# Sample-state update of the second layer: decay shared out between Activation and Pool, one add per head on the Vector engine, with the PE, Pool and Activation order adjusted

A Trainium2 kernel in raw Bass, reviewed for correctness before it was run.

## The reference

~~~python
import jax, jax.numpy as jnp
from jax import lax
import numpy as np
D_MODEL = 1024
BATCH = 1
SEQ = 2048
DEPTH = 2
DEC_BATCH = 8
DEC_SEQ = 16
PAST_LEN = 128
CHUNK = 64
N_PAST_CHUNKS = 8
PAST_BAND = N_PAST_CHUNKS * CHUNK
BAND = (N_PAST_CHUNKS + 1) * CHUNK
MIX_WIDTH = 3 * D_MODEL // 4
X_WIDTH = D_MODEL // 4
D_INNER = MIX_WIDTH + X_WIDTH
HD_A = 64
H_A = MIX_WIDTH // HD_A
REL_CLIP = 128
DK_B = 128
DV_B = 128
H_B = MIX_WIDTH // DK_B
H_X = 4
HD_X = X_WIDTH // H_X
N_MEM = 256
N_MIXERS = 2
N_A = (DEPTH + 1) // 2
N_B = DEPTH // 2
D_PROJ = 3 * MIX_WIDTH + X_WIDTH + D_INNER
EPS = 1e-6
NEG = -1e30
F32 = jnp.float32
kernel_name = 'hybrid_streaming_encoder_step'
def rmsnorm(x, g):
    x32 = x.astype(F32)
    y = x32 * lax.rsqrt(jnp.mean(x32 * x32, axis=-1, keepdims=True) + EPS)
    return (y * g.astype(F32)).astype(x.dtype)
def heads(t, h, d):
    return t.reshape(*t.shape[:-1], h, d)
def rel_bias_lookup(table, dist):
    idx = jnp.clip(dist, -REL_CLIP, REL_CLIP) + REL_CLIP
    return table[:, idx].astype(F32)
def band_attn_prompt(q, k, v, table):
    b, t = q.shape[:2]
    nc = t // CHUNK
    qc = q.reshape(b, nc, CHUNK, H_A, HD_A)
    pad = ((0, 0), (N_PAST_CHUNKS, 0), (0, 0), (0, 0), (0, 0))
    kp = jnp.pad(k.reshape(b, nc, CHUNK, H_A, HD_A), pad)
    vp = jnp.pad(v.reshape(b, nc, CHUNK, H_A, HD_A), pad)
    kb = jnp.concatenate([kp[:, j:j + nc] for j in range(N_PAST_CHUNKS + 1)], axis=2)
    vb = jnp.concatenate([vp[:, j:j + nc] for j in range(N_PAST_CHUNKS + 1)], axis=2)
    s = jnp.einsum('bcqhd,bckhd->bchqk', qc, kb).astype(F32) * (HD_A ** -0.5)
    dist = PAST_BAND + jnp.arange(CHUNK)[:, None] - jnp.arange(BAND)[None, :]
    s = s + rel_bias_lookup(table, dist)
    valid = (jnp.arange(BAND) // CHUNK)[None, :] >= (N_PAST_CHUNKS - jnp.arange(nc))[:, None]
    s = jnp.where(valid[None, :, None, None, :], s, NEG)
    p = jax.nn.softmax(s, axis=-1).astype(v.dtype)
    o = jnp.einsum('bchqk,bckhd->bcqhd', p, vb)
    return o.reshape(b, t, MIX_WIDTH)
def band_attn_sample(q, k, v, k_cache, v_cache, table):
    b, s_len = q.shape[:2]
    L = k_cache.shape[1]
    kk = jnp.concatenate([k_cache.astype(k.dtype), k], axis=1)
    vv = jnp.concatenate([v_cache.astype(v.dtype), v], axis=1)
    s = jnp.einsum('bqhd,bkhd->bhqk', q, kk).astype(F32) * (HD_A ** -0.5)
    dist = L + jnp.arange(s_len)[:, None] - jnp.arange(L + s_len)[None, :]
    s = s + rel_bias_lookup(table, dist)
    p = jax.nn.softmax(s, axis=-1).astype(v.dtype)
    o = jnp.einsum('bhqk,bkhd->bqhd', p, vv)
    return o.reshape(b, s_len, MIX_WIDTH)
def hgrn2_inputs(a, b, c, lb):
    q = heads(a, H_B, DK_B).astype(F32)
    z = heads(b, H_B, DK_B).astype(F32)
    i = heads(c, H_B, DV_B).astype(F32)
    lbh = lb.reshape(H_B, DK_B)
    log_f = jnp.logaddexp(jnp.log(lbh), jnp.log1p(-lbh) + jax.nn.log_sigmoid(z))
    k = (1.0 - lbh) * jax.nn.sigmoid(-z)
    return q, k, i, log_f
def hgrn2_block(S, q, k, i, log_f):
    t = q.shape[1]
    A = jnp.cumsum(log_f, axis=1)
    causal = jnp.tril(jnp.ones((t, t), dtype=bool))
    diff = A[:, :, None] - A[:, None, :]
    decay = jnp.exp(jnp.where(causal[None, :, :, None, None], diff, -jnp.inf))
    attn = jnp.einsum('bthk,btshk,bshk->bhts', q, decay, k)
    o = jnp.einsum('bhts,bshv->bthv', attn, i) + jnp.einsum('bthk,bhkv->bthv', q * jnp.exp(A), S)
    a_last = A[:, -1]
    S_new = jnp.exp(a_last)[..., None] * S + jnp.einsum('bshk,bshv->bhkv', k * jnp.exp(a_last[:, None] - A), i)
    return S_new, o
def hgrn2_prompt(q, k, i, log_f):
    b, t = q.shape[:2]
    nb = t // CHUNK
    def to_blocks(u):
        return u.reshape(b, nb, CHUNK, *u.shape[2:]).swapaxes(0, 1)
    S0 = jnp.zeros((b, H_B, DK_B, DV_B), F32)
    S, o = lax.scan(lambda S, xs: hgrn2_block(S, *xs), S0,
                    (to_blocks(q), to_blocks(k), to_blocks(i), to_blocks(log_f)))
    return S, o.swapaxes(0, 1).reshape(b, t, H_B, DV_B)
def hgrn2_out(o, g, dtype):
    o = rmsnorm(o, g.reshape(H_B, DV_B))
    return o.reshape(*o.shape[:-2], MIX_WIDTH).astype(dtype)
def mem_kv(mem, g, w):
    kv = rmsnorm(mem, g) @ w
    return heads(kv[..., :X_WIDTH], H_X, HD_X), heads(kv[..., X_WIDTH:], H_X, HD_X)
def cross_attn(q, mk, mv):
    s = jnp.einsum('bthd,bmhd->bhtm', q, mk.astype(q.dtype)).astype(F32) * (HD_X ** -0.5)
    p = jax.nn.softmax(s, axis=-1).astype(q.dtype)
    o = jnp.einsum('bhtm,bmhd->bthd', p, mv.astype(q.dtype))
    return o.reshape(*o.shape[:-2], X_WIDTH)
def in_proj(x, g, w):
    p = rmsnorm(x, g) @ w
    m = MIX_WIDTH
    return (p[..., :m], p[..., m:2 * m], p[..., 2 * m:3 * m],
            heads(p[..., 3 * m:3 * m + X_WIDTH], H_X, HD_X), p[..., 3 * m + X_WIDTH:])
def out_proj(x, mix_o, xq, mk, mv, gate, w):
    y = jnp.concatenate([mix_o, cross_attn(xq, mk, mv)], axis=-1) * jax.nn.silu(gate)
    return x + y @ w
def setup_inputs(seed: int = 0) -> dict:
    key = jax.random.key(seed)
    ks = jax.random.split(key, 18)
    band_len = min(PAST_BAND, PAST_LEN)
    def nrm(k, shape, s=1.0):
        return s * jax.random.normal(k, shape, F32)
    return {
        'x_prompt': nrm(ks[0], (BATCH, SEQ, D_MODEL)),
        'x_sample': nrm(ks[1], (DEC_BATCH, DEC_SEQ, D_MODEL)),
        'cache_a_k': nrm(ks[2], (N_A, DEC_BATCH, band_len, H_A, HD_A)),
        'cache_a_v': nrm(ks[3], (N_A, DEC_BATCH, band_len, H_A, HD_A)),
        'state_b': nrm(ks[4], (N_B, DEC_BATCH, H_B, DK_B, DV_B), 0.3),
        'cache_mem_k': nrm(ks[5], (DEPTH, DEC_BATCH, N_MEM, H_X, HD_X)),
        'cache_mem_v': nrm(ks[6], (DEPTH, DEC_BATCH, N_MEM, H_X, HD_X)),
        'mem_prompt': nrm(ks[7], (BATCH, N_MEM, D_MODEL)),
        'ln_g': 1.0 + nrm(ks[8], (DEPTH, D_MODEL), 0.02),
        'w_in': nrm(ks[9], (DEPTH, D_MODEL, D_PROJ), D_MODEL ** -0.5),
        'w_out': nrm(ks[10], (DEPTH, D_INNER, D_MODEL), D_INNER ** -0.5),
        'rel_bias_table': nrm(ks[11], (N_A, H_A, 2 * REL_CLIP + 1), 0.5),
        'lower_bounds': nrm(ks[12], (N_B, MIX_WIDTH)),
        'hgrn_norm_g': 1.0 + nrm(ks[13], (N_B, MIX_WIDTH), 0.02),
        'mem_norm_g': 1.0 + nrm(ks[14], (DEPTH, D_MODEL), 0.02),
        'w_mem_kv': nrm(ks[15], (DEPTH, D_MODEL, 2 * X_WIDTH), D_MODEL ** -0.5),
        'final_g': 1.0 + nrm(ks[16], (D_MODEL,), 0.02),
    }
def reference(x_prompt, x_sample, cache_a_k, cache_a_v, state_b, cache_mem_k, cache_mem_v, mem_prompt,
              ln_g, w_in, w_out, rel_bias_table, lower_bounds, hgrn_norm_g, mem_norm_g, w_mem_kv, final_g):
    lb_all = jnp.cumsum(jax.nn.softmax(lower_bounds.astype(F32), axis=0), axis=0)
    lb_all = lb_all - lb_all[:1]
    xp, xs = x_prompt, x_sample
    ak_p, av_p, sb_p, mk_pl, mv_pl, ak_s, av_s, sb_s = [], [], [], [], [], [], [], []
    for l in range(DEPTH):
        j = l // N_MIXERS
        mk_p, mv_p = mem_kv(mem_prompt, mem_norm_g[l], w_mem_kv[l])
        a_p, b_p, c_p, xq_p, g_p = in_proj(xp, ln_g[l], w_in[l])
        a_s, b_s, c_s, xq_s, g_s = in_proj(xs, ln_g[l], w_in[l])
        if l % N_MIXERS == 0:
            k_p, v_p = heads(b_p, H_A, HD_A), heads(c_p, H_A, HD_A)
            o_p = band_attn_prompt(heads(a_p, H_A, HD_A), k_p, v_p, rel_bias_table[j])
            k_s, v_s = heads(b_s, H_A, HD_A), heads(c_s, H_A, HD_A)
            o_s = band_attn_sample(heads(a_s, H_A, HD_A), k_s, v_s, cache_a_k[j], cache_a_v[j], rel_bias_table[j])
            keep = min(PAST_BAND, k_p.shape[1])
            ak_p.append(k_p[:, -keep:])
            av_p.append(v_p[:, -keep:])
            ak_s.append(k_s)
            av_s.append(v_s)
        else:
            S_p, o = hgrn2_prompt(*hgrn2_inputs(a_p, b_p, c_p, lb_all[j]))
            o_p = hgrn2_out(o, hgrn_norm_g[j], xp.dtype)
            S_s, o = hgrn2_block(state_b[j].astype(F32), *hgrn2_inputs(a_s, b_s, c_s, lb_all[j]))
            o_s = hgrn2_out(o, hgrn_norm_g[j], xs.dtype)
            sb_p.append(S_p.astype(xp.dtype))
            sb_s.append(S_s.astype(state_b.dtype))
        xp = out_proj(xp, o_p, xq_p, mk_p, mv_p, g_p, w_out[l])
        xs = out_proj(xs, o_s, xq_s, cache_mem_k[l], cache_mem_v[l], g_s, w_out[l])
        mk_pl.append(mk_p)
        mv_pl.append(mv_p)
    y_prompt = rmsnorm(xp, final_g)
    y_sample = rmsnorm(xs, final_g)
    return (y_prompt, y_sample, jnp.stack(ak_p), jnp.stack(av_p), jnp.stack(sb_p), jnp.stack(mk_pl), jnp.stack(mv_pl),
            jnp.stack(ak_s), jnp.stack(av_s), jnp.stack(sb_s))
_drawn_inputs = setup_inputs
def setup_inputs(seed=0):
    import zlib
    import numpy as np
    out = dict(_drawn_inputs(seed))
    spreads = {}
    factors = {'hgrn_norm_g': 6.024, 'mem_norm_g': 2.773, 'final_g': 2.858}
    for name, (base, spread) in spreads.items():
        noise = np.random.default_rng([zlib.crc32(name.encode()), seed]).standard_normal(out[name].shape)
        drawn = base * np.exp(spread * noise) if base else spread * noise
        out[name] = __import__('jax').numpy.asarray(drawn.astype(out[name].dtype))
    for name, factor in factors.items():
        out[name] = (out[name] * factor).astype(out[name].dtype)
    return out
~~~

## The kernel before

This version passed the check below.

Parts that the change does not touch are left out, as marked.

~~~python
from contextlib import ExitStack
import concourse.bass as bass
from concourse import mybir
F32 = mybir.dt.float32
F32R = mybir.dt.float32r
U32 = mybir.dt.uint32
ALU = mybir.AluOpType
ACT = mybir.ActivationFunctionType
AX_X = mybir.AxisListType.X
P = 128
D = 1024
KD = D // P
SEQ = 2048
NT = SEQ // P
TS = NT
NTOK = SEQ + P
SB, SL = 8, 16
MIX = 768
MG = MIX // P
HA, HD = 12, 64
HX = 4
NMEM = 256
XW = HX * HD
NG = (3 * MIX + XW + D) // P
CHUNK = 64
BAND = 640
CLIP = 128
EPS = 1e-6
DEPTH = 2
BIG = 1e30
GQ, GK, GV, GX, GG = 0, MG, 2 * MG, 3 * MG, 3 * MG + 2
HALF, SHALF = 2 * P, P // 2
PASSES, TERMS, WPAIRS = NT // 4, 7, NG // 2
STEPS = TERMS * WPAIRS
ORDER = [0, 1, 2] + list(range(GG // 2, NG // 2)) + list(range(3, GG // 2))
# ... lines 36 to 50 left out
BLOCKS = [(0, 512), (512, 512), (1024, 384), (1408, 384), (1792, 384)]
NBLK = len(BLOCKS)
# ... lines 53 to 70 left out
class Semaphores:
# ... lines 72 to 75 left out
    def __call__(self, name):
        self.held.append(self.ctx.enter_context(self.nc.semaphore(name)))
        return self.held[-1]
    def software(self, name):
        return self._software.enter_context(self.nc.semaphore(name))
# ... lines 81 to 101 left out
class Keep:
# ... lines 103 to 109 left out
    def widen(self, eng, ext, ext_row, h):
        eng.wait_ge(self.s_row, 16)
        eng.dma_start(ext[h:h + 1], ext_row[h:h + 1].unsqueeze(1).to_broadcast([1, P, 768])).then_inc(self.s_ext, 16)
class Early:
    COUNT, TILES = 5, [TS, 0, 1, 2, 3]
# ... lines 115 to 144 left out
class Opening:
    RING = 5
    SWIDE = 2 * P + P
# ... lines 148 to 196 left out
class Sample:
    STEPS = 4
    def __init__(self, sem, sb, far):
# ... lines 200 to 216 left out
        self.s_store2 = [sem(f"pj1_stg{i}") for i in range(2)]
    def two(self, a, width):
        return a.rearrange("p (n two m) -> p n two m", two=2, m=width)
    def product(self, nc, dve):
        dve.wait_ge(self.s_ld, 48)
        nc.vector.tensor_tensor(self.qm[1], self.q, self.f, ALU.mult).then_inc(self.s_q1, 1)
    def step(self, nc, dve, i):
# ... lines 224 to 233 left out
        nc.vector.tensor_tensor(two(self.km[2 * m], m)[:, :, 0], two(self.km[m], m)[:, :, 0],
                                tot[:, :, 1].to_broadcast([P, n, m]), ALU.mult)
        nc.vector.tensor_tensor(self.tm[2 * m].unsqueeze(2), tot[:, :, 0], tot[:, :, 1], ALU.mult).then_inc(self.s_st, 1)
    def carry(self, nc, act, i):
        m, two = 1 << (i - 1), self.two
# ... lines 239 to 243 left out
        nc.scalar.copy(two(self.qm[2 * m], m)[:, :, 0], two(self.qm[m], m)[:, :, 0])
        nc.scalar.copy(two(self.km[2 * m], m)[:, :, 1], two(self.km[m], m)[:, :, 1]).then_inc(self.s_ca, 1)
class Halves:
    SLOTS = TERMS + 2
    SUMS = {0: ((0, 0), (1, 1), ALU.add), 2: ((1, 0), (0, 0), ALU.subtract), 4: ((0, 1), (1, 1), ALU.subtract),
            5: ((0, 0), (0, 1), ALU.add), 6: ((1, 0), (1, 1), ALU.add)}
    PLAIN = {1: (0, 0), 3: (1, 1)}
# ... lines 251 to 278 left out
    MADE = {0: {0: 1, 2: 2, 4: 3, 5: 4, 6: 5}, 1: {0: 1, 6: 2, 2: 3, 5: 4, 4: 5}}
# ... lines 280 to 295 left out
class Terms:
    SUMS = {0: ((0, 0), (1, 1), ALU.add), 1: ((1, 0), (1, 1), ALU.add), 3: ((0, 0), (0, 1), ALU.add),
            5: ((1, 0), (0, 0), ALU.subtract), 6: ((0, 1), (1, 1), ALU.subtract)}
    PLAIN = {2: (1, 1), 4: (0, 0)}
    ON_DVE, ON_POOL = (0, 1, 3), (5, 6)
# ... lines 301 to 332 left out
    def summed(self, eng, c, j):
        if j in self.ON_DVE:
            eng.wait_ge(self.s_dve, len(self.ON_DVE) * c + self.ON_DVE.index(j) + 1)
        else:
            eng.wait_ge(self.s_pool, len(self.ON_POOL) * c + self.ON_POOL.index(j) + 1)
    def freed(self, eng, step):
        old = step - TERMS
# ... lines 340 to 385 left out
class Room:
    WIDE = 2 * (HALF + SHALF)
# ... lines 388 to 402 left out
def hybrid_encoder(nc, x_prompt, x_sample, cache_a_k, cache_a_v, state_b, cache_mem_k, cache_mem_v, mem_prompt,
# ... lines 404 to 407 left out
    with top, nc.allow_non_contiguous_dma(reason="channel vectors onto partitions, and the small bias table"):
        def dram(name, shape):
            return nc.dram_tensor(name, shape, F32, kind="Internal").ap()
        def sb_in(ctx):
            return lambda name, shape, dt=F32: ctx.enter_context(nc.sbuf_tensor(name, shape, dt))
        def sb_far_in(ctx):
            return lambda name, shape, dt=F32: ctx.enter_context(nc.sbuf_tensor(name, shape, dt, side="right"))
        def ps_in(ctx):
            return lambda name, shape, dt=F32: ctx.enter_context(nc.psum_tensor(name, shape, dt))
# ... lines 417 to 510 left out
def begin(nc, sem, sb_in, ps_in, v, x, w, x_of, keep):
# ... lines 512 to 514 left out
    RING, PIECES, PER = 5, 8, 2
    order = ["m0", "m1", TS, 0, 1, 2, 3]
    S_ALL = len(order)
    s_in = [sem(f"bg_in{i}") for i in range(S_ALL)]
    HELD = [0, 1, 2, 3, 0, 1, 0, 1]
# ... lines 520 to 531 left out
    LAST = S_ALL - 1
# ... lines 533 to 538 left out
    with ExitStack() as ctx:
# ... lines 540 to 548 left out
        TP = [[ps(f"bg_tp{i}{h}", [P, 512]) for h in range(2)] for i in range(2)]
        KV = [ps(f"bg_kv{i}", [P, 512]) for i in range(4)]
        with nc.Block() as block:
# ... lines 552 to 601 left out
            def _(act):
# ... lines 603 to 612 left out
                def values(l):
                    act.wait_ge(s_piece, PIECES // DEPTH * (l + 1))
                    for t in range(2):
                        nc.scalar.copy(kv[:, 2 * l + t], KV[2 * l + t][:]).then_inc(s_kvev, 1)
                def keys(l):
                    act.wait_ge(s_kt, l + 1)
# ... lines 619 to 659 left out
            def _(dve):
# ... lines 661 to 685 left out
                for s in range(S_ALL):
# ... lines 687 to 699 left out
                    else:
                        for h in range(2):
# ... lines 702 to 704 left out
                            if order[s] == TS:
                                for i, at in enumerate((0, HALF)):
                                    nc.vector.tensor_tensor(x.raw0[h, i][:, :, at:at + SHALF], turned[:, :, i * SHALF:(i + 1) * SHALF],
                                                            gain.to_broadcast([P, 4, SHALF]), ALU.mult).then_inc(x.s_raw, 1)
                            else:
                                i, at = order[s] // 2, order[s] % 2 * P + (SHALF if order[s] < 2 else 0)
# ... lines 711 to 778 left out
def project(nc, l, sem, ps_in, v, x, w, x_of, proj, keep, room, early, samp, opening):
    ident, g_ln, neg_half = v["ident"], v["g_ln"], v["neg_half"]
    ALL, TILES = PASSES * STEPS, 4 * (PASSES - 1)
# ... lines 782 to 788 left out
    TURNS = [(0, 0), (1, 0), (2, 0), (0, 1), (3, 1), (4, 1), (3, 0), (4, 0), (1, 1), (2, 1)]
    ON_ACT = [(2, 0), (4, 1), (4, 0), (2, 1)]
    LOWS = {5: 1, 6: 3, 8: 0, 10: 2, 12: 4, 13: 5, 14: 6}
    if l:
        x.evacuated = 8
    RAWS, TURNED = x.evacuated, len(TURNS) * l
# ... lines 795 to 802 left out
    COUNT = {plain: 0, gate: 1, forget: 2}
# ... lines 804 to 815 left out
    NOUT, LATER = (3, 13) if l else (2, 11)
    def stored(q):
        return 16 * sum(1 + 2 * (i < WPAIRS) for i in range(q % NOUT, q + 1, NOUT))
    with ExitStack() as ctx:
# ... lines 820 to 834 left out
        TP = ps(f"pj{l}_tp", [P, 512])
        SPACE = [B76[:, 0], B76[:, 1], B1[:], B52[:, 1], B4[:], B52[:, 0], TP[:], B3[:]]
        BANK = [B1[:], B52[:, 1], B4[:], B52[:, 0], B3[:], B76[:, 1], B76[:, 0]]
# ... lines 838 to 856 left out
        with nc.Block() as block:
# ... lines 858 to 935 left out
            def _(pool):
                def load_raw(c):
                    pool.wait_ge(w.s_dve, len(w.ON_DVE) * (c - 1))
                    pool.wait_ge(w.s_pool, len(w.ON_POOL) * (c - 1))
                    if TERMS * (c - 2) < w.whole:
                        pool.wait_ge(w.s_mm, TERMS * (c - 2) + 5)
# ... lines 942 to 975 left out
            def _(act):
# ... lines 977 to 1021 left out
                else:
                    early.left(act, v["s_stx"])
                    for n in range(len(TURNS)):
                        if TURNS[n] in ON_ACT:
                            first_half(n)
                    act.wait_ge(s_rawa, len(ON_ACT))
                    x.high(nc, act, 0, 0)
                    x.high(nc, act, 0, 1)
# ... lines 1030 to 1063 left out
            def _(dve):
# ... lines 1065 to 1082 left out
                def gated(q, row):
# ... lines 1084 to 1086 left out
                    if kind_of(q) == gate:
                        dve.wait_ge(s_sig, n + 1)
                        nc.vector.tensor_tensor(mine, mine, sig[:, row, cols], ALU.mult).then_inc(s_post, 1)
                    else:
                        g = 2 * ORDER[column(q)] + row - GK
                        dve.wait_ge(s_sig, n + 2)
                        nc.vector.tensor_scalar(sig[:, row, cols], sig[:, row, cols], lb1[:, g:g + 1], None, ALU.mult).then_inc(s_post, 1)
                        nc.vector.tensor_scalar(mine, mine, lb1[:, g:g + 1], lb[:, g:g + 1], ALU.mult, ALU.add).then_inc(s_post, 1)
                def first_half(n):
                    i, kh = TURNS[n]
# ... lines 1097 to 1099 left out
                    if i == 0:
                        for h, at in enumerate((0, HALF)):
                            nc.vector.tensor_tensor(x.raw0[kh, h][:, :, at:at + SHALF], turned[:, :, h * SHALF:(h + 1) * SHALF],
                                                    gain.to_broadcast([P, 4, SHALF]), ALU.mult).then_inc(x.s_raw, 1)
                    else:
                        nc.vector.tensor_tensor(x.raw0[kh, (i - 1) // 2][:, :, place_of(i)], turned, gain.to_broadcast([P, 4, P]), ALU.mult
# ... lines 1106 to 1114 left out
                else:
# ... lines 1116 to 1125 left out
                    dve.wait_ge(x.s_raw, 8)
                    dve.wait_ge(s_rawa, len(ON_ACT))
                    x.add(nc, dve, 0, 2)
                    w.add(nc, dve, 3)
# ... lines 1130 to 1181 left out
            def _(pe):
                def turn(i, kh):
# ... lines 1184 to 1186 left out
                    elif l:
                        pe.wait_ge(x.s_raw, RAWS)
                        pe.wait_ge(s_rawa, len(ON_ACT))
                    for k in range(4):
                        at = (4 * kh + k) * P
# ... lines 1192 to 1209 left out
                for step in range(ALL):
# ... lines 1211 to 1219 left out
                    else:
                        if not kept(step):
                            pe.wait_ge(w.s_lo, made(step) - w.whole)
                        if c == (w.whole // TERMS if p == 0 else 0):
                            pe.wait_ge(x.s_lo, TERMS * p + (list(LOWS.values()).index(j) if l and p == 0 else j) + 1)
                    if j == 0 or j == 3:
                        wait(pe, s_cp, 3 * (q - 1) + (1 if j == 0 else 3))
# ... lines 1227 to 1247 left out
class Next:
    MASKED, BLK = 6, P // 4
    ROWS, LATE_ROWS = (0, 1, 2, 3, 6, 7, 4, 5), (6, 7)
# ... lines 1251 to 1262 left out
    def load_values(self, sp, proj, t):
        sp.dma_start(self.vT[:], self.cols(proj, GV, MG, t)).then_inc(self.s_ldv, 16)
    def load_queries(self, sp, proj, t):
        sp.dma_start(self.xq[:], self.cols(proj, GX, 2, t)).then_inc(self.s_ldq, 16)
    def load_tile(self, sp, proj, kgate, t):
        for buf, src in ((self.q, self.cols(proj, GQ, MG, t)), (self.f, self.cols(proj, GK, MG, t)), (self.k, self.cols(kgate, 0, MG, t))):
            sp.dma_start(buf[:].rearrange("p (h n) -> p h n", n=P), src).then_inc(self.s_ldt, 16)
    def load_gate(self, sp, proj, t):
        sp.dma_start(self.gate[:, 0:3], self.cols(proj, GG, 3, t)).then_inc(self.s_ldg, 16)
        sp.dma_start(self.gate[:, 4:7], self.cols(proj, GG + 3, 3, t)).then_inc(self.s_ldg, 16)
        sp.dma_start(self.gate[:, 3:KD:4], self.cols(proj, GG + MG, 2, t)).then_inc(self.s_ldg, 16)
def sample_mix(nc, sem, sb_in, sb_far_in, ps_in, v, o_s, woh, wol, wor, samp, ahead):
    ident, proj, seqmask, neg_half = v["ident"], v["proj"], v["seqmask"], v["neg_half"]
    l, LEVELS, QUADS, QR, H3 = 1, 5, 4, 32, MG // 2
    ROWS, PLAIN_ROWS = Next.ROWS, (4, 5)
    s_out, s_offs = ahead.s_out, sem("sm_offs")
    s_ld, s_li, s_lx, s_lvals, s_lk = samp.s_ld, samp.s_li, samp.s_lx, samp.s_lvals, samp.s_lk
    s_q1, s_st, s_ca = samp.s_q1, samp.s_st, samp.s_ca
    s_ls = [sem(f"sm_ls{h}") for h in range(MG)]
    s_lw = [sem(f"sm_lw{r}") for r in range(KD)]
    c_pool, c_dve, s_lv, s_cp = (sem(f"sm_{n}") for n in ("cpool", "cdve", "lv", "cp"))
    s_ti, s_ia, s_tk, s_ka, s_kt, s_ke = (sem(f"sm_{n}") for n in ("ti", "ia", "tk", "ka", "kt", "ke"))
    s_sc, s_mn, s_exp, s_xt, s_xp, s_pv = (sem(f"sm_{n}") for n in ("sc", "mn", "exp", "xt", "xp", "pv"))
    s_qz, s_kz, s_o, s_kv, s_dec, s_new = (sem(f"sm_{n}") for n in ("qz", "kz", "o", "kv", "dec", "new"))
    s_sq, s_ms, s_rs, s_rx, s_wh, s_wl, s_wlp = (sem(f"sm_{n}") for n in ("sq", "ms", "rs", "rx", "wh", "wl", "wlp"))
    with ExitStack() as ctx:
        sb, ps = sb_in(ctx), ps_in(ctx)
        q, k, iT, qm, km, tm = samp.q, samp.k, samp.iT, samp.qm, samp.km, samp.tm
        far = sb_far_in(ctx)
        kT = [far("sm_kT1", [P, 2, SB * P])]
        far("sm_pad2", [P, D])
        far("sm_steps_held", [P, 3 * MIX + MIX * 15 // 16])
        raw, xq = samp.raw, samp.xq
        am, inat, knat = (sb(f"sm_{n}", [P, MIX]) for n in ("a", "inat", "knat"))
        masks = ahead.masks
        st = sb("sm_state", [P, SB, MG, P])
        kz = [sb(f"sm_kz{i}", [P, 2, P]) for i in range(2)]
        junk = sb("sm_junk", [P, P])
        ssq, ms, rs = (sb(f"sm_{n}", [P, MG]) for n in ("ssq", "ms", "rs"))
        ind, par = (sb(f"sm_{n}", [P, 2]) for n in ("ind", "par"))
        offs = sb("sm_offs", [P, 512])
        pt = [sb(f"sm_pt{u}", [P, 512]) for u in range(HX)]
        mn, tot, rx = (sb(f"sm_{n}", [P, HX]) for n in ("mn", "tot", "rx"))
        qz = [sb(f"sm_qz{i}", [P, SB * P]) for i in range(2)]
        seen = sb("sm_se", [P, HX, 512])
# ... lines 1308 to 1311 left out
        XA = ps("sm_X", [P, 4 * 512])
        X = [XA[:, 512 * i:512 * (i + 1)] for i in range(4)]
        TP = [ps(f"sm_TP{i}", [P, 512]) for i in range(2)]
        OB = ps("sm_OB", [P, 1024])
# ... lines 1316 to 1319 left out
        def score_bank(u):
            return X[2 + u if u < 2 else u - 2]
        def sums_of(h):
            return XA[:].rearrange("p (qd two n) -> p qd two n", qd=QUADS, two=2)[:, :, h % 2]
        def gain(k):
            return v["g_hgrn"][:, k:k + 1] if k < MG else 1.0
        with nc.Block() as block:
            @block.sync
            def _(sp):
# ... lines 1329 to 1333 left out
                for h in range(MG):
                    sp.dma_start(st[:, :, h], v["state_b"][0, :, h].rearrange("b k v -> k b v")).then_inc(s_ls[h], 16)
                def load_row(r):
                    sp.dma_start(wraw[r], v["w_out"][l, ROWS[r] * P:(ROWS[r] + 1) * P]).then_inc(s_lw[r], 16)
                for r in range(KD):
                    load_row(r)
                sp.wait_ge(s_ke, SB)
                ahead.load_gate(sp, proj, TS)
                ahead.load_tile(sp, proj, v["kgate"], 0)
                ahead.load_values(sp, proj, 0)
                ahead.load_queries(sp, proj, 0)
                for h in range(MG):
                    sp.wait_ge(s_new, h + 1)
                    sp.dma_start(v["b_state_sample"][0, :, h].rearrange("b k v -> k b v"), st[:, :, h]).then_inc(s_out, 16)
            @block.gpsimd
            def _(pool):
# ... lines 1350 to 1354 left out
                def pairs_of(i):
                    m = 1 << (i - 1)
                    nb = P // (2 * m)
                    view = masks[:, i].rearrange("p (b two m) -> p b two m", two=2, m=m)
                    link(nc.gpsimd.memset(view[:, :, 0, :], 0.0))
                    sel = view[:, :, 1, :]
                    link(nc.gpsimd.affine_select(out=sel, in_=sel, compare_op=ALU.is_ge, fill=0.0, base=0,
                                                 pattern=[[-2 * m, nb], [0, m]], channel_multiplier=1))
                    link(nc.gpsimd.affine_select(out=sel, in_=sel, compare_op=ALU.is_ge, fill=0.0, base=m - 1,
                                                 pattern=[[2 * m, nb], [0, m]], channel_multiplier=-1))
                for i in range(1, LEVELS):
                    pairs_of(i)
                for z in qz:
                    link(nc.gpsimd.memset(z[:], 0.0))
                for i in range(LEVELS, Next.MASKED):
                    pairs_of(i)
                pool.wait_ge(c_dve, 2)
                nc.gpsimd.tensor_copy(offs[:].rearrange("p (two n) -> p two n", two=2), par[:].unsqueeze(2).to_broadcast([P, 2, 256])
                                      ).then_inc(s_offs, 1)
                link(nc.gpsimd.tensor_tensor(ahead.own[:], masks[:, :, 0:Next.BLK], masks[:, :, Next.BLK:2 * Next.BLK], ALU.add))
                for b in (2, 3):
                    link(nc.gpsimd.tensor_tensor(ahead.own[:], ahead.own[:], masks[:, :, b * Next.BLK:(b + 1) * Next.BLK], ALU.add))
                for r in PLAIN_ROWS:
                    pool.wait_ge(s_wh, r + 1)
                    nc.gpsimd.tensor_tensor(wol[:, ROWS[r]], wraw[r], woh[:, ROWS[r]].bitcast(F32), ALU.subtract).then_inc(s_wlp, 1)
                pool.wait_ge(s_ms, 1)
                nc.gpsimd.tensor_tensor(rs[:], ms[:], neg_half[:, 0:MG], ALU.pow).then_inc(s_rs, 1)
            def masked(i):
                return 3 + 3 * i
            @block.tensor
            def _(pe):
                def level(i):
                    m = 0 if i == 0 else 1 << (i - 1)
                    if i == 0:
                        pe.wait_ge(s_ld, 48)
                    elif i == 1:
                        pe.wait_ge(s_q1, 1)
                    else:
                        pe.wait_ge(s_st, i - 1)
                        pe.wait_ge(s_ca, i - 1)
                    wait(pe, s_cp, 2 * (i - 1))
                    for c in range(2):
                        for h, hs, at in heads_of(c):
# ... lines 1398 to 1416 left out
                def scores(u):
                    if u == 0:
                        pe.wait_ge(s_lx, 16)
                        pe.wait_ge(s_ke, SB)
                        pe.wait_ge(s_cp, 2 * (LEVELS - 1))
                    if u == 2:
# ... lines 1423 to 1447 left out
                def output(h):
                    hs = slice(h * P, (h + 1) * P)
                    if h == 0:
                        pe.wait_ge(s_cp, 2 * LEVELS)
                        pe.wait_ge(s_ia, 2)
                    pe.wait_ge(s_qz, h + 1)
                    pe.wait_ge(s_ls[h], 16)
                    nc.tensor.matmul(OB[:, hs], am[:, hs], inat[:, hs], start=True, stop=False)
                    for b in (0, 2, 4, 6, 1, 3, 5, 7):
                        rows = slice(QR * (b // 2), QR * (b // 2 + 1))
                        at = b * P + QR * (b // 2)
                        ins = nc.tensor.matmul(OB[rows, hs], qz[h % 2][:, at:at + QR], st[:, b, h], start=False,
                                               stop=(b % 2 == 1))
                    ins.then_inc(s_o, 1)
                def sums(h):
                    hs = slice(h * P, (h + 1) * P)
                    pe.wait_ge(s_kz, h + 1)
                    if h == 0:
                        pe.wait_ge(s_exp, HX)
                    wait(pe, s_new, h)
                    for b in range(SB):
                        rows = slice(QR * (b // 2), QR * (b // 2 + 1))
                        ins = nc.tensor.matmul(sums_of(h)[:, b // 2, b % 2 * P:(b % 2 + 1) * P], kz[h % 2][rows, b % 2],
                                               inat[rows, hs], start=True, stop=True)
                    ins.then_inc(s_kv, 1)
                pe.wait_ge(s_li, 16)
                six(iT, s_ti)
                level(0)
                level(1)
                pe.wait_ge(s_ia, 2)
                pe.wait_ge(s_st, LEVELS - 1)
                pe.wait_ge(s_ca, LEVELS - 1)
                six(km[16], s_tk)
                level(2)
                keys_turn(0)
# ... lines 1483 to 1515 left out
            def _(dve):
                link = Chain(dve, c_dve)
                def place(i):
                    dve.wait_ge(s_lv, i + 1)
                    dve.wait_ge(c_pool, masked(i))
                    for c in range(2):
                        if i:
                            dve.wait_ge(s_cp, 2 * (i - 1) + c + 1)
                        nc.vector.copy_predicated(three(am[:, 384 * c:384 * c + 384]),
                                                  masks[:, i:i + 1].bitcast(U32).to_broadcast([P, H3, P]),
                                                  three(X[2 * (i % 2) + c][:, 0:384])).then_inc(s_cp, 1)
                def least(u):
                    dve.wait_ge(s_sc, u + 1)
                    nc.vector.tensor_tensor_reduce(se[u][:], score_bank(u), offs[:], 1.0, 3e38, ALU.add, ALU.min,
                                                   mn[:, u:u + 1]).then_inc(s_mn, 1)
                def spread_queries(h):
                    wait(dve, s_o, h - 1)
                    nc.vector.tensor_copy(bass.AP(qz[h % 2][:].tensor, 0, [[SB * P, P], [P + SL, SB], [1, SL]]),
                                          qm[16][:, h * P:(h + 1) * P].rearrange("p (b n) -> p b n", n=SL)).then_inc(s_qz, 1)
                def spread_keys(h):
                    wait(dve, s_kv, h - 1)
                    nc.vector.tensor_tensor(kz[h % 2][:], knat[:, h * P:(h + 1) * P].unsqueeze(1).to_broadcast([P, 2, P]),
                                            ind[:].unsqueeze(2).to_broadcast([P, 2, P]), ALU.mult).then_inc(s_kz, 1)
                def update(h):
                    dve.wait_ge(s_kv, h + 1)
                    if h % 2 == 0:
                        dve.wait_ge(s_dec, h // 2 + 1)
                        mine = st[:, :, h].rearrange("p (qd two) n -> p qd two n", two=2)
                        nc.vector.tensor_tensor(mine, mine, sums_of(h).rearrange("p qd (two n) -> p qd two n", two=2), ALU.add
                                                ).then_inc(s_new, 1)
                        return
                    dve.wait_ge(s_o, h + 1)
                    for b in range(SB):
                        ins = nc.vector.scalar_tensor_tensor(out=st[:, b, h], in0=st[:, b, h], scalar=tm[16][:, h * SB + b:h * SB + b + 1],
                                                             in1=sums_of(h)[:, b // 2, b % 2 * P:(b % 2 + 1) * P],
                                                             op0=ALU.mult, op1=ALU.add)
                    ins.then_inc(s_new, 1)
                def weights_low(r):
                    k = ROWS[r]
                    dve.wait_ge(s_wh, r + 1)
                    nc.vector.scalar_tensor_tensor(out=wol[:, k], in0=wraw[r], scalar=gain(k), in1=woh[:, k].bitcast(F32),
                                                   op0=ALU.mult, op1=ALU.subtract).then_inc(s_wl, 1)
                link(nc.vector.tensor_reduce(ind[:], seqmask[:].rearrange("p (b two) -> p two b", two=2), AX_X, ALU.add))
                link(nc.vector.tensor_scalar(par[:], ind[:], -BIG, BIG, ALU.mult, ALU.add))
                for i in range(LEVELS):
                    place(i)
                dve.wait_ge(s_st, LEVELS - 1)
                dve.wait_ge(s_ca, LEVELS - 1)
                dve.wait_ge(c_pool, masked(LEVELS - 1) + 2)
                spread_queries(0)
                spread_queries(1)
                dve.wait_ge(s_ka, 2)
# ... lines 1568 to 1596 left out
            def _(act):
# ... lines 1598 to 1608 left out
                def probs(u):
                    act.wait_ge(s_xt, u + 1)
                    nc.scalar.copy(pt[u][:], TP[u % 2][:]).then_inc(s_xp, 1)
                def decay(h):
                    act.wait_ge(s_o, h + 1)
                    for b in range(SB):
                        ins = nc.scalar.activation(st[:, b, h], st[:, b, h], ACT.Copy, scale=tm[16][:, h * SB + b:h * SB + b + 1])
                    ins.then_inc(s_dec, 1)
                def square(h):
                    act.wait_ge(s_o, 4 if h < 4 else MG)
                    if h >= 4:
                        act.wait_ge(s_pv, HX)
                    wait(act, s_sq, h)
                    nc.scalar.activation(junk[:], OB[:, h * P:(h + 1) * P], ACT.Square, accum_out=ssq[:, h:h + 1]).then_inc(s_sq, 1)
                def weights_high(r):
                    k = ROWS[r]
                    act.wait_ge(s_lw[r], 16)
# ... lines 1626 to 1628 left out
                six_copy(knat, s_tk, s_ka)
                for b in range(SB):
                    keys_copy(b)
                for u in range(HX):
                    exp(u)
                probs(0)
                probs(1)
                decay(0)
                probs(2)
                probs(3)
                weights_high(0)
                decay(2)
                weights_high(1)
                weights_high(2)
                for h in range(4):
                    square(h)
                weights_high(3)
                weights_high(4)
                decay(4)
                for r in range(5, KD):
                    weights_high(r)
                square(4)
                square(5)
def prompt_band(nc, l, sem, sb_in, sb_far_in, ps_in, v, early, opening):
    ident, proj, mem_kT, mem_v, seqmask = (v[n] for n in ("ident", "proj", "mem_kT", "mem_v", "seqmask"))
    PAIRS, RING, LOW = KD, Opening.RING, 3
    TILES = NT + 1
    U_ALL = TILES * PAIRS
    XP, QUADS, QR = HX // 2, 4, 32
    SWIDE = Opening.SWIDE
    FIRST = (6, 0, 7, 1, 2, 3, 4, 5)
    s_sc, s_min, s_exp, s_rs, s_tp, s_eva, s_evd, s_pv, s_gr = (
        sem(f"pb_{n}") for n in ("sc", "min", "exp", "rs", "tp", "eva", "evd", "pv", "gr"))
    s_tv, s_va, s_vd, s_y, s_yh, s_yl, s_op, s_xadd, s_bias, s_rb = (
        sem(f"pb_{n}") for n in ("tv", "va", "vd", "y", "yh", "yl", "op", "xadd", "bias", "rb"))
    s_kt, s_kea, s_ked, s_tk, s_tka, s_tkd, s_off, s_wl, s_wh = (
        sem(f"pb_{n}") for n in ("kt", "kea", "ked", "tk", "tka", "tkd", "off", "wl", "wh"))
    s_ldk, s_ldx = ([sem(f"pb_{n}{i}") for i in range(2)] for n in ("ldk", "ldx"))
    s_ldq, s_ldv, s_ldg = ([first, sem(f"pb_{n}1")] for n, first in (("ldq", opening.s_ldq), ("ldv", opening.s_ldv), ("ldg", opening.s_ldg)))
# ... lines 1668 to 1674 left out
    with ExitStack() as ctx:
# ... lines 1676 to 1709 left out
        SC, TP = [six[:, 0], six[:, 1]], six[:, 2]
        OB = ps("pb_OB", [P, 512])
        OP = ps("pb_OP", [P, 512])
# ... lines 1713 to 1716 left out
        KEYS = [own, late, [opening.k2], [own[0]], [late[0]], [vspare[:, 0]], [own[0]], [late[0]]]
        VALS = [[vspare[:, 0], vspare[:, 1]], [vspare[:, 2], kspare], [opening.v2], [own[1]], [late[1]], [vspare[:, 1]],
                [vspare[:, 2]], [own[1]]]
        TURN = [OP[:], SC[0][:, 512:1024], SC[1][:, 512:1024]]
        def turned_half(p):
            at = P + p % 2 * 2 * P
            return slice(at, at + 2 * P)
        def keys_of(p, qd):
            if p == 0:
                return kring[:, qd, P:RING * P]
# ... lines 1727 to 1757 left out
        FROM = [[0, 1536], [896, 2432]]
# ... lines 1759 to 1768 left out
        with nc.Block() as block:
# ... lines 1770 to 1888 left out
            def _(pool):
# ... lines 1890 to 1892 left out
                def spread(u):
# ... lines 1894 to 1896 left out
                    nc.gpsimd.tensor_copy(rb[u % 2][:].rearrange("p (h n) -> p h n", n=HD),
                                          rs[:, at:at + 2].unsqueeze(2).to_broadcast([P, 2, HD])).then_inc(s_rb, 1)
                for u in range(U_ALL):
                    T, p = step(u)
# ... lines 1901 to 1922 left out
            def _(pe):
# ... lines 1924 to 2097 left out
                def project(job, first, last):
                    for n in range(first, last):
# ... lines 2100 to 2107 left out
                        if job == 0 and part == 0 and half == 0:
                            pe.wait_ge(s_wl, FIRST.index(group_of(0, k)) + 1)
                        cs = slice(half * 512, half * 512 + 512)
                        ins = nc.tensor.matmul(sum_of(job, half), (yl if part == 2 else yh)[job % 2][:, k],
# ... lines 2112 to 2161 left out
            def _(dve):
                def low_min(u, h):
# ... lines 2164 to 2172 left out
                    elif T == 0:
                        if p == XP and h == 0:
                            dve.wait_ge(s_sb, 32 * SB)
                        add = bias[:, 2 * (p - XP) + h, 0:SWIDE]
                    else:
# ... lines 2178 to 2214 left out
                def keys_out_high(n, dst):
                    dve.wait_ge(s_tk, n + 1)
                    nc.vector.tensor_copy(dst[:, 384:MIX], TP[:, 512:896]).then_inc(s_tkd, 1)
                def weights_low(i):
                    k = FIRST[i]
                    dve.wait_ge(s_wh, i + 1)
# ... lines 2221 to 2313 left out
            def _(act):
# ... lines 2315 to 2343 left out
                def keys_out_low(n, dst):
# ... lines 2345 to 2347 left out
                    nc.scalar.copy(dst[:, 0:384], TP[:, 0:384]).then_inc(s_tka, 1)
                def weights_high(i):
                    k = FIRST[i]
                    act.wait_ge(s_w[k], 16)
# ... lines 2352 to 2409 left out
def prompt_hgrn(nc, l, sem, sb_in, ps_in, v, o_s, woh, wol, wor, ahead):
    ident, proj, mem_kT, mem_v, neg_half = (v[n] for n in ("ident", "proj", "mem_kT", "mem_v", "neg_half"))
    LEVELS, MASKED, STEPS, CHUNKS, LATE, BLK = 8, Next.MASKED, 7, 2 * KD, 11, Next.BLK
    JOBS = NT + 1
# ... lines 2414 to 2427 left out
    with ExitStack() as ctx:
# ... lines 2429 to 2452 left out
        SC = [ps(f"hg_SC{i}", [P, 512]) for i in range(3)]
        TP = ps("hg_TP", [P, 1024])
        OB = [ps(f"hg_OB{i}", [P, 512]) for i in range(2)]
        OP = ps("hg_OP", [P, 512])
        GROUPS = (0, 1, 2, 6, 3, 4, 5, 7)
        def heads_of(c):
            return [(h, slice(h * P, (h + 1) * P), slice((h - H3 * c) * P, (h - H3 * c + 1) * P)) for h in range(H3 * c, H3 * c + H3)]
        def three(a):
            return a.rearrange("p (h n) -> p h n", n=P)
        def two(a, width):
            return a[:].rearrange("p (n two m) -> p n two m", two=2, m=width)
        def tile_of(job):
# ... lines 2465 to 2480 left out
        with nc.Block() as block:
# ... lines 2482 to 2518 left out
            def _(pool):
# ... lines 2520 to 2523 left out
                def power(t, c):
                    pool.wait_ge(s_ms, 2 * t + c + 1)
                    wait(pool, s_o, 2 * t + c - 1)
                    cs = slice(H3 * c, H3 * c + H3)
                    nc.gpsimd.tensor_tensor(rs6[:, cs], ms[:, cs], neg_half[:, cs], ALU.pow).then_inc(s_rs, 1)
                def spread(t):
                    pool.wait_ge(s_inv, t + 1)
                    wait(pool, s_kn, 2 * t)
                    nc.gpsimd.tensor_copy(rb[:], rs[:].unsqueeze(2).to_broadcast([P, HX, HD])).then_inc(s_rb, 1)
                def final_power(job):
                    at = job % 2
# ... lines 2535 to 2559 left out
                pool.wait_ge(s_state, 2 * NT)
                pool.dma_start(v["b_state_prompt"][0, 0].rearrange("h k v -> k h v"), three(st[:])).then_inc(s_stx[1], 16)
                final_power(NT - 1)
                store(NT - 1)
# ... lines 2564 to 2566 left out
            N_INIT = 3
            @block.tensor
            def _(pe):
# ... lines 2570 to 2622 left out
                def turn_outputs(job, c):
                    if job:
                        pe.wait_ge(s_o, 2 * (job - 1) + c + 1)
                        if job < JOBS - 1:
                            pe.wait_ge(s_id if c else s_ia, job + 1)
# ... lines 2628 to 2704 left out
                def update(t, c):
                    pe.wait_ge(s_knd if c else s_kna, t + 1)
                    sc = claim(t + 1, ("kv", c))
                    for h, hs, at in heads_of(c):
                        ins = nc.tensor.matmul(sc[:, at], knat[:, c, at], inat[t % 2][:, hs], start=True, stop=True)
                    ins.then_inc(s_kv, 1)
                for t in range(NT):
                    if t:
# ... lines 2713 to 2760 left out
            def _(dve):
# ... lines 2762 to 2765 left out
                def norm(t, c):
                    dve.wait_ge(s_rs, 2 * t + c + 1)
                    wait(dve, s_ot, 2 * t + c + 1)
                    nc.vector.tensor_tensor(three(o[:, 384 * c:384 * c + 384]), three(OB[c][:, 0:384]),
                                            rs6[:, H3 * c:H3 * c + H3].unsqueeze(2).to_broadcast([P, H3, P]), ALU.mult
                                            ).then_inc(s_o, 1)
                def state(t, c):
                    dve.wait_ge(s_kv, 2 * t + c + 1)
                    for h, hs, at in heads_of(c):
                        ins = nc.vector.scalar_tensor_tensor(out=st[:, hs], in0=st[:, hs], scalar=tm[128][:, h:h + 1],
# ... lines 2776 to 2817 left out
                def step(t, i):
# ... lines 2819 to 2829 left out
                    nc.vector.tensor_tensor(two(km[2 * m], m)[:, :, 0], two(km[m], m)[:, :, 0],
                                            tot_m[:, :, 1].to_broadcast([P, n, m]), ALU.mult)
                    nc.vector.tensor_tensor(tm[2 * m][:].unsqueeze(2), tot_m[:, :, 0], tot_m[:, :, 1], ALU.mult).then_inc(s_st, 1)
                def place(t, i):
                    dve.wait_ge(s_lv, LEVELS * t + i + 1)
# ... lines 2835 to 2851 left out
                def inverse(t):
                    dve.wait_ge(s_exp, HX * t + HX)
                    nc.vector.reciprocal(rs[:], tot[:]).then_inc(s_inv, 1)
                def weights_low(r):
                    k = Next.ROWS[r]
                    nc.vector.scalar_tensor_tensor(out=wol[:, k], in0=wor[:, k], scalar=v["g_hgrn"][:, k:k + 1],
# ... lines 2858 to 2929 left out
            def _(act):
                def carry(t, i):
# ... lines 2932 to 2937 left out
                    nc.scalar.copy(two(qm[2 * m], m)[:, :, 0], two(qm[m], m)[:, :, 0])
                    nc.scalar.copy(two(km[2 * m], m)[:, :, 1], two(km[m], m)[:, :, 1]).then_inc(s_ca, 1)
                def values(t):
                    act.wait_ge(s_tv, t + 1)
# ... lines 2942 to 3024 left out
_INS = ['x_prompt', 'x_sample', 'cache_a_k', 'cache_a_v', 'state_b', 'cache_mem_k', 'cache_mem_v', 'mem_prompt',
        'ln_g', 'w_in', 'w_out', 'rel_bias_table', 'lower_bounds', 'hgrn_norm_g', 'mem_norm_g', 'w_mem_kv', 'final_g']
_OUTS = [(1, 2048, 1024), (8, 16, 1024), (1, 1, 512, 12, 64), (1, 1, 512, 12, 64), (1, 1, 6, 128, 128),
         (2, 1, 256, 4, 64), (2, 1, 256, 4, 64), (1, 8, 16, 12, 64), (1, 8, 16, 12, 64), (1, 8, 6, 128, 128)]
def kernel(**inputs):
# ... lines 3030 to 3035 left out
    for name in _INS:
        a = _np.ascontiguousarray(inputs[name])
        arrays[f"in_{name}_dram"] = a
        args.append(nc.dram_tensor(f"in_{name}_dram", a.shape, _mybir.dt.from_np(a.dtype), kind="ExternalInput").ap())
    for i, shape in enumerate(_OUTS):
        args.append(nc.dram_tensor(f"out_{i}_dram", shape, F32, kind="ExternalOutput").ap())
# ... lines 3042 to 3045 left out
~~~

## The change

The change takes the per-head decay of the sample recurrent state off the Vector engine. Heads 0 and 2 are decayed on Activation, and heads 1, 3, 4 and 5 are decayed on Pool with one broadcast multiply each, counted by a new semaphore `s_dep`. The Vector engine then does a single add per head instead of eight fused multiply-adds for the odd heads. The key-value sums of one head may start while the previous head is being added, since adjacent heads use alternate halves of the PSUM banks, and the weight rows on Activation and Pool are reordered so that the norm statistics come out earlier.

~~~diff
--- before.py
+++ after.py
@@ -1274,17 +1274,18 @@
 def sample_mix(nc, sem, sb_in, sb_far_in, ps_in, v, o_s, woh, wol, wor, samp, ahead):
     ident, proj, seqmask, neg_half = v["ident"], v["proj"], v["seqmask"], v["neg_half"]
     l, LEVELS, QUADS, QR, H3 = 1, 5, 4, 32, MG // 2
     ROWS, PLAIN_ROWS = Next.ROWS, (4, 5)
+    ON_ACT, ON_POOL = (0, 2), (1, 3, 4, 5)
     s_out, s_offs = ahead.s_out, sem("sm_offs")
     s_ld, s_li, s_lx, s_lvals, s_lk = samp.s_ld, samp.s_li, samp.s_lx, samp.s_lvals, samp.s_lk
     s_q1, s_st, s_ca = samp.s_q1, samp.s_st, samp.s_ca
     s_ls = [sem(f"sm_ls{h}") for h in range(MG)]
     s_lw = [sem(f"sm_lw{r}") for r in range(KD)]
     c_pool, c_dve, s_lv, s_cp = (sem(f"sm_{n}") for n in ("cpool", "cdve", "lv", "cp"))
     s_ti, s_ia, s_tk, s_ka, s_kt, s_ke = (sem(f"sm_{n}") for n in ("ti", "ia", "tk", "ka", "kt", "ke"))
     s_sc, s_mn, s_exp, s_xt, s_xp, s_pv = (sem(f"sm_{n}") for n in ("sc", "mn", "exp", "xt", "xp", "pv"))
-    s_qz, s_kz, s_o, s_kv, s_dec, s_new = (sem(f"sm_{n}") for n in ("qz", "kz", "o", "kv", "dec", "new"))
+    s_qz, s_kz, s_o, s_kv, s_dec, s_dep, s_new = (sem(f"sm_{n}") for n in ("qz", "kz", "o", "kv", "dec", "dep", "new"))
     s_sq, s_ms, s_rs, s_rx, s_wh, s_wl, s_wlp = (sem(f"sm_{n}") for n in ("sq", "ms", "rs", "rx", "wh", "wl", "wlp"))
     with ExitStack() as ctx:
         sb, ps = sb_in(ctx), ps_in(ctx)
         q, k, iT, qm, km, tm = samp.q, samp.k, samp.iT, samp.qm, samp.km, samp.tm
@@ -1373,13 +1374,20 @@
                                       ).then_inc(s_offs, 1)
                 link(nc.gpsimd.tensor_tensor(ahead.own[:], masks[:, :, 0:Next.BLK], masks[:, :, Next.BLK:2 * Next.BLK], ALU.add))
                 for b in (2, 3):
                     link(nc.gpsimd.tensor_tensor(ahead.own[:], ahead.own[:], masks[:, :, b * Next.BLK:(b + 1) * Next.BLK], ALU.add))
-                for r in PLAIN_ROWS:
+                for n, h in enumerate(ON_POOL):
+                    pool.wait_ge(s_o, h + 1)
+                    wait(pool, s_dep, n)
+                    nc.gpsimd.tensor_tensor(st[:, :, h], st[:, :, h], tm[16][:, h * SB:(h + 1) * SB].unsqueeze(2).to_broadcast([P, SB, P]),
+                                            ALU.mult).then_inc(s_dep, 1)
+                def weights_low(r):
                     pool.wait_ge(s_wh, r + 1)
                     nc.gpsimd.tensor_tensor(wol[:, ROWS[r]], wraw[r], woh[:, ROWS[r]].bitcast(F32), ALU.subtract).then_inc(s_wlp, 1)
+                weights_low(PLAIN_ROWS[0])
                 pool.wait_ge(s_ms, 1)
                 nc.gpsimd.tensor_tensor(rs[:], ms[:], neg_half[:, 0:MG], ALU.pow).then_inc(s_rs, 1)
+                weights_low(PLAIN_ROWS[1])
             def masked(i):
                 return 3 + 3 * i
             @block.tensor
             def _(pe):
@@ -1463,9 +1471,9 @@
                     hs = slice(h * P, (h + 1) * P)
                     pe.wait_ge(s_kz, h + 1)
                     if h == 0:
                         pe.wait_ge(s_exp, HX)
-                    wait(pe, s_new, h)
+                    wait(pe, s_new, h - 1)
                     for b in range(SB):
                         rows = slice(QR * (b // 2), QR * (b // 2 + 1))
                         ins = nc.tensor.matmul(sums_of(h)[:, b // 2, b % 2 * P:(b % 2 + 1) * P], kz[h % 2][rows, b % 2],
                                                inat[rows, hs], start=True, stop=True)
@@ -1537,20 +1545,15 @@
                     nc.vector.tensor_tensor(kz[h % 2][:], knat[:, h * P:(h + 1) * P].unsqueeze(1).to_broadcast([P, 2, P]),
                                             ind[:].unsqueeze(2).to_broadcast([P, 2, P]), ALU.mult).then_inc(s_kz, 1)
                 def update(h):
                     dve.wait_ge(s_kv, h + 1)
-                    if h % 2 == 0:
-                        dve.wait_ge(s_dec, h // 2 + 1)
-                        mine = st[:, :, h].rearrange("p (qd two) n -> p qd two n", two=2)
-                        nc.vector.tensor_tensor(mine, mine, sums_of(h).rearrange("p qd (two n) -> p qd two n", two=2), ALU.add
-                                                ).then_inc(s_new, 1)
-                        return
-                    dve.wait_ge(s_o, h + 1)
-                    for b in range(SB):
-                        ins = nc.vector.scalar_tensor_tensor(out=st[:, b, h], in0=st[:, b, h], scalar=tm[16][:, h * SB + b:h * SB + b + 1],
-                                                             in1=sums_of(h)[:, b // 2, b % 2 * P:(b % 2 + 1) * P],
-                                                             op0=ALU.mult, op1=ALU.add)
-                    ins.then_inc(s_new, 1)
+                    if h in ON_ACT:
+                        dve.wait_ge(s_dec, ON_ACT.index(h) + 1)
+                    else:
+                        dve.wait_ge(s_dep, ON_POOL.index(h) + 1)
+                    mine = st[:, :, h].rearrange("p (qd two) n -> p qd two n", two=2)
+                    nc.vector.tensor_tensor(mine, mine, sums_of(h).rearrange("p qd (two n) -> p qd two n", two=2), ALU.add
+                                            ).then_inc(s_new, 1)
                 def weights_low(r):
                     k = ROWS[r]
                     dve.wait_ge(s_wh, r + 1)
                     nc.vector.scalar_tensor_tensor(out=wol[:, k], in0=wraw[r], scalar=gain(k), in1=woh[:, k].bitcast(F32),
@@ -1643,13 +1646,13 @@
                 for h in range(4):
                     square(h)
                 weights_high(3)
                 weights_high(4)
-                decay(4)
-                for r in range(5, KD):
-                    weights_high(r)
+                weights_high(5)
                 square(4)
                 square(5)
+                for r in range(6, KD):
+                    weights_high(r)
 def prompt_band(nc, l, sem, sb_in, sb_far_in, ps_in, v, early, opening):
     ident, proj, mem_kT, mem_v, seqmask = (v[n] for n in ("ident", "proj", "mem_kT", "mem_v", "seqmask"))
     PAIRS, RING, LOW = KD, Opening.RING, 3
     TILES = NT + 1
~~~

## The check

The check is the build for the chip, then a run in the instruction-level simulator with its race detector on. The run must end, and the outputs must be finite and agree with the reference within bounds. The ways it can end:

A. it passes
B. a data race: two accesses to the same memory (SBUF, PSUM or DRAM) that nothing orders, a PSUM bank conflict among them
C. a semaphore race: a wait that different increments can meet, or an increment or clear that is not ordered with a wait and can change what the wait sees
D. deadlock or hang: instructions wait on each other for ever, whether the build finds the cycle, the simulator stops, or the run times out
E. NaN or inf turns up in an output or on the way
F. wrong values: finite, but they differ from the reference by more than the check allows
G. a read of memory that was never written or still holds another tile's data, or an access out of bounds
H. the build refuses the kernel: no space, an operand or instruction that the hardware rules do not allow, or a check of the builder such as low-precision accumulation
I. the chip stops the program with an error

## The review, before the run

**State `st[:, :, h]`.** The DMA that loads it raises `s_ls[h]`. PE waits for that in `output(h)`, reads the state and raises `s_o`. Pool waits `pool.wait_ge(s_o, h + 1)`, multiplies in place and raises `s_dep`. The Vector engine then waits on `s_dec` or `s_dep` and adds, and the store waits `s_new` at `h + 1`. Every handover is ordered.

**Counts.**
- `ON_POOL.index(h) + 1` gives 1, 2, 3, 4 for heads 1, 3, 4, 5. Pool increments four times in that order.
- `ON_ACT` gives 1 and 2, which matches `decay(0)` and `decay(2)`. The removed `decay(4)` has no remaining wait in the lines shown.
- `s_new` still rises once per head, six in all. `s_wlp` still rises twice.

**Decay factors `tm[16]`.** The tile is 48 columns wide, and `h * SB:(h + 1) * SB` picks the eight columns of one head. Pool reaches the last write transitively: the Vector engine waits `s_st` before `spread_queries`, `s_qz` releases `output`, and `s_o` releases Pool. Activation already relied on the same path.

**Deadlock.** From other engines, the Pool decays need only `s_o`. The old odd-head update needed the same `s_o` counts for heads 1, 3 and 5. Pool's `weights_low(4)` needs `s_wh` at 5 and `weights_low(5)` needs 6. Activation issues `weights_high(0)` to `weights_high(5)` before `square(4)`, so these two waits of Pool do not depend on `square(4)`. Rows 6 and 7 come later and nothing visible in this block waits on them. No cycle is found.

**Shapes and numerics.** The `mine` add used for even heads is now also used for odd heads. `sums_of(h)` has shape [P, 4, 256] for either parity. Multiply then add replaces a fused form with the same operations. Pool touches SBUF only.

**PSUM banks under `XA`: the doubtful place.** `XA` is 2048 fp32 columns, which is four 512-column banks. `sums_of(h)` views it as (qd 4, two 2, n 256) and takes `h % 2`. Head h therefore uses columns 0–255 or 256–511 of **every one of the four banks**. Heads h and h−1 share all four banks and differ only in the half.

The old wait was `wait(pe, s_new, h)`: the update of head h−1 is finished before PE writes. The new one is `wait(pe, s_new, h - 1)`, which covers only the update of head h−2. That protects the bytes being overwritten, but not the bank.

With h = 1 the threshold is 0, so on the helper's evident convention there is no wait at all. `sums(1)` then needs only `s_kz` at 2. `update(0)` starts once `s_kv` is 1, and reads columns 0–255 of banks 0–3 while PE writes columns 256–511 of the same banks. The kz operand has 128 columns, so the output covers all 128 partitions and all quadrants. The Trainium skill's page "PSUM — Partial Sum Buffer" says that TensorE and VectorE on one bank and quadrant collide even at disjoint columns.

Could `s_kz` order them after all? `spread_keys(h)` waits only `s_kv` at h−1, since `kz` has two slots. The natural Vector order makes keys 0 and 1 before `update(0)`, so `s_kz` at 2 says nothing about that update. The exact Vector and PE order is in lines left out, and an accidental edge through `s_qz` is possible. The edit itself aims at this overlap, though.

The rest of the file orders such pairs by bank. `square` waits `4 if h < 4 else MG` so that PE has finished with the whole bank of `OB`, and for h ≥ 4 it also waits `s_pv`. The scores and place levels use whole separate banks.

**Least trust:** `wait(pe, s_new, h - 1)` against the PSUM read in `update(h - 1)`.

**Smaller risks.** One more semaphore could exceed the supply. The race check might compare bytes only, in which case this passes.

A 0.26, B 0.65, C 0.02, D 0.02, E 0.01, F 0.01, G 0.01, H 0.01, I 0.01

Forecast: B

## The result

The version failed with a data race.

~~~text
PsumBankConflict: PSUM bank conflict (core 0): DVE READ(sm_X) and the earlier PE WRITE(sm_X) both use PSUM bank 0, partitions 0-31, and nothing orders them: the earlier instruction is PE instruction #13869 and engine DVE is only synchronized with PE instructions through #13842. Two engines may not access one 2048-byte PSUM bank within the same 32-partition quadrant at the same time, reads included and whether or not their bytes overlap (here partitions 0-127 on PE and 0-127 on DVE): the bank is one single-ported RAM per partition and the hardware does not arbitrate. On trn2 the NEFF runs to completion and NRT reports TRAINIUM_NC_ERROR_TYPE_PSUM_COLLISION (NRT_EXEC_COMPLETED_WITH_ERR, code 1004), a colliding read can return corrupted data and a colliding Activation or DVE write is mostly dropped; measured for every pairing of a PE write, an Activation read or write and a DVE read or write in one block, clean across quadrants and across banks. Order the two with a semaphore wait, or put them on different banks. (neuron-cc's scheduler fences such pairs, in a pass concourse does not run; Tile serializes the accesses to each PSUM bank.)
Prior Instruction I-32589 :  PE Matmult out=[dt.float32@sm_X_set+384:[[2048, 128], [1, 128]]] in=[dt.float32@sm_inat_set+128:[[768, 32], [1, 128]], dt.float32@sm_kz1_set+128:[[256, 32], [1, 128]]] start_tensor_calc=True stop_tensor_calc=True tile_size=(32, 128) tile_position=(0, 0) 
Current Instruction I-32812 : DVE TensorTensor wait:S[sm_dec]>=1 out=[dt.float32@sm_state_set:[[6144, 128], [768, 8], [1, 128]]] in=[dt.float32@sm_state_set:[[6144, 128], [768, 8], [1, 128]], dt.float32@sm_X_set:[[2048, 128], [512, 4], [1, 256]]] op=AluOpType.add  update:S[sm_new]++1
~~~

## The repair

A later version passed the same check. Against the failing version:

~~~diff
--- before.py
+++ after.py
@@ -1466,19 +1466,19 @@
                         at = b * P + QR * (b // 2)
                         ins = nc.tensor.matmul(OB[rows, hs], qz[h % 2][:, at:at + QR], st[:, b, h], start=False,
                                                stop=(b % 2 == 1))
                     ins.then_inc(s_o, 1)
                 def sums(h):
                     hs = slice(h * P, (h + 1) * P)
                     pe.wait_ge(s_kz, h + 1)
                     if h == 0:
                         pe.wait_ge(s_exp, HX)
-                    wait(pe, s_new, h - 1)
+                    wait(pe, s_new, h)
                     for b in range(SB):
                         rows = slice(QR * (b // 2), QR * (b // 2 + 1))
                         ins = nc.tensor.matmul(sums_of(h)[:, b // 2, b % 2 * P:(b % 2 + 1) * P], kz[h % 2][rows, b % 2],
                                                inat[rows, hs], start=True, stop=True)
                     ins.then_inc(s_kv, 1)
                 pe.wait_ge(s_li, 16)
                 six(iT, s_ti)
                 level(0)
                 level(1)
~~~

## Why

**The conflicting pair.** The PE instruction in the message writes `sm_X_set+384`. It reads `sm_inat_set+128` and `sm_kz1_set+128`, with `tile_size=(32, 128)` at `tile_position=(0, 0)`.

In `sums(h)` the operand `inat[rows, hs]` begins at column `h * P`, so 128 means h = 1. `kz[h % 2]` is then `kz[1]`, and its offset of 128 with the first row group is `kz[1][rows, 1]` for b = 1. The output `sums_of(1)[:, 0, 128:256]` starts at 256 + 128 = 384, as printed.

The DVE instruction adds into `sm_state_set` at offset 0 and reads `sm_X_set:[[2048, 128], [512, 4], [1, 256]]`. That is columns 0–255 of each of four 512-column banks. It waits on `sm_dec` and updates `sm_new`, so it is `update(0)`.

**Why the banks meet.** `sums_of` splits `XA` as `"p (qd two n) -> p qd two n"` and takes `h % 2`. One bank is 2048 bytes, or 512 fp32 columns. Neighbouring heads therefore never share a byte, yet each uses a half of all four banks. Every matmul of `sums` also writes 128 partitions, hence all four quadrants.

**Why nothing orders them.** The change turned `wait(pe, s_new, h)` into `wait(pe, s_new, h - 1)`. Before, `sums(1)` needed one increment of `s_new`, which is the end of `update(0)`. After, its threshold is 0.

What remains is `pe.wait_ge(s_kz, h + 1)`. PE reached the second matmul of `sums(1)` before `update(0)` ran, so `spread_keys(1)` must come ahead of `update(0)` on DVE, and `s_kz` says nothing about that update.

In the other direction, `update(0)` waits `s_kv` at 1, which the last matmul of `sums(0)` raises. That covers nothing in `sums(1)`. The message says the same: DVE is synchronized with PE only through #13842, and the write is #13869.

For h from 2 to 5 the new threshold covers the updates through `update(h - 2)` and likewise not `update(h - 1)`. The run stopped at the first pair. Whether `s_kz` happens to order the later ones depends on lines left out, so the evidence does not settle it.

**The repair.** Its one changed line restores `wait(pe, s_new, h)`. PE may write for head h only after h updates have finished, which includes `update(h - 1)`. `update(h)` already follows `sums(h)` through `s_kv`. The two engines then take strict turns on the four banks.

This is a true cure by a semaphore, paid for with the overlap the edit aimed at. It does not hide the accesses from the check.

The rest of the edit stays as it was and passes: the Pool decays with `s_dep`, the single add per head, and the moved weight rows. None of them caused this fault.

**Another layout (not run).** One way to keep the overlap would be to give neighbouring heads different banks. A head needs 8 × 128 = 1024 columns, which fits in two banks. However, the present layout gives each 32-row group its own bank. With two banks, two row groups would write one bank. The Trainium skill's page "PSUM — Partial Sum Buffer" reports that TensorE writes from different row tiles into one bank and quadrant also collide.

## On a chip

Yes, if the two accesses overlap in time: the same PSUM page reports that a TensorE write and a VectorE read on one bank and quadrant collide even at disjoint columns, that colliding reads mostly get wrong data, and that the run completes with status 1004. Here the wrong data would enter `st[:, :, 0]`, which is stored to `b_state_sample`. This rests on that page, on the tool message and on the code; no chip run is shown.

## The review in hindsight

The forecast was right, and so was the pair of instructions. The deciding step was to turn the view into bank numbers: "columns 0–255 or 256–511 of **every one of the four banks**". It then took h = 1, where the new threshold is 0, and looked for another edge. "`s_kz` at 2 says nothing about that update" is confirmed by the run, since PE had already issued a matmul of `sums(1)` when `update(0)` read.

The review described the read as running while PE writes. The message has the PE write earlier and the DVE read after it. The fault is the same, because neither direction is ordered.

One doubt stayed open: "The race check might compare bytes only". The list under The check names a PSUM bank conflict under B, so this was a weak reason to give passing a fair share.

## What to carry to other kernels

When a wait is relaxed because two steps use different halves of a PSUM tile, write out the bank of each half: 512 fp32 columns make one bank. Disjoint columns in one bank and 32-partition quadrant still need an order between PE and the Vector engine, even when the Vector engine only reads. Put real numbers into a shifted threshold for the first trips, and check whether any remaining wait still covers the instruction the old one covered.
